# A change to a kernel

A Trainium2 kernel in raw Bass. Each change is traced through the code before it is run; then its result is given, and at the end why.

## The inputs

From the reference program:

~~~python
D_MODEL = 1024
BATCH = 1
SEQ = 512
DEPTH = 1
DA_HEADS = 4
DA_HEAD_DIM = 64
DA_V_DIM = 2 * DA_HEAD_DIM
DA_QK_WIDTH = DA_HEADS * 2 * DA_HEAD_DIM
DA_WIDTH = DA_HEADS * DA_V_DIM
Q_BLOCK = 128
HB_HEADS = 4
HB_HEAD_DIM = 64
HB_WIDTH = HB_HEADS * HB_HEAD_DIM
MAX_NEG_LOGIT = 80.0
GC_HEADS = 4
GC_KEY_DIM = 32
GC_VAL_DIM = 64
GC_KEY_WIDTH = GC_HEADS * GC_KEY_DIM
GC_WIDTH = GC_HEADS * GC_VAL_DIM
GC_GATE_RANK = 16
GC_GATE_NORMALIZER = 16.0
CHUNK = 64
N_BRANCH = 3
D_FF = 4 * D_MODEL
N_MOD = 6
EPS = 1e-6
IN_SIZES = (DA_QK_WIDTH, DA_QK_WIDTH, DA_WIDTH,
            HB_WIDTH, HB_WIDTH, HB_WIDTH, HB_WIDTH, HB_WIDTH,
            GC_KEY_WIDTH, GC_KEY_WIDTH, GC_WIDTH, GC_WIDTH,
            GC_GATE_RANK, GC_GATE_RANK,
            N_BRANCH * D_MODEL)
D_IN = (2 * DA_QK_WIDTH + DA_WIDTH + 5 * HB_WIDTH + 2 * GC_KEY_WIDTH + 2 * GC_WIDTH
        + 2 * GC_GATE_RANK + N_BRANCH * D_MODEL)
DEPTH_2 = 2
N_MIXERS = 2
N_ATTN_LAYERS = (DEPTH_2 + 1) // 2
def setup_inputs(seed=0):
    out = dict(first_inputs(seed))
    for name, value in second_inputs(seed + 1).items():
        if name != "x":
            out[name + "_2"] = value
    return out
def setup_inputs(seed=0):
    import zlib
    import numpy as np
    out = dict(_drawn_inputs(seed))
    spreads = {}
    factors = {'diff_lambda': 2.667,
     'diff_subln_g': 3.711,
     'hgrn_norm_g': 6.04,
     'gla_gate_b': 8.0,
     'gla_norm_g': 7.155,
     'sgu_ln_g_2': 3.682,
     'sgu_ln_b_2': 21.902,
     'ffn_conv_b_2': 3.491,
     'sgu_b_s_2': 4.88}
    for name, (base, spread) in spreads.items():
        noise = np.random.default_rng([zlib.crc32(name.encode()), seed]).standard_normal(out[name].shape)
        drawn = base * np.exp(spread * noise) if base else spread * noise
        out[name] = __import__('jax').numpy.asarray(drawn.astype(out[name].dtype))
    for name, factor in factors.items():
        out[name] = (out[name] * factor).astype(out[name].dtype)
    return out
~~~

## The kernel

This version passes the check below. Parts that the changes do not touch are left out, as marked.

~~~python
import concourse.bass as bass
from concourse import mybir
F32 = mybir.dt.float32
F32R = mybir.dt.float32r
U8 = mybir.dt.uint8
ALU = mybir.AluOpType
ACT = mybir.ActivationFunctionType
AX = mybir.AxisListType.X
ADD, SUB, MUL, MAX, MIN = ALU.add, ALU.subtract, ALU.mult, ALU.max, ALU.min
T = 512
# ... lines 11 to 17 stand in the diff
        u.append((tag, [(w, k, n) for k, n in parts], c))
    full = [(0, 8)]
    for i in range(8):
        cols("ada_w", "ada", full, [(256 * i, 256)])
    cols("w_in", "cqk", full, [(2816, 256)])
# ... lines 23 to 68 left out
    def ffn(i):
        wi, wo = f"ffn_w_in_2.{i}", f"ffn_w_out_2.{i}"
        pair(wi, lambda t: cols(wi, "fi", full, [(128 * t, 128), (2816 + 128 * t, 128)]), 1, wo, [8, 8, 6])
# ... lines 72 to 96 left out
NM = sum(w for _, w in MIXC)
def build(nc, wts, xt, vec, mixc, masks, distw, wst, bsr, out, spill):
# ... lines 99 to 101 left out
    sems = {e: nc.alloc_semaphore(f"s_{e.lower()}") for e in lists}
# ... lines 103 to 111 left out
    def op(e, fn, *waits, inc=True):
        if inc:
            count[e] += 1
        lists[e].append((list(flat(waits)), fn, (sems[e], 1) if inc else None))
        return (e, count[e]) if inc else None
    def dma(e, name, dst, src, *waits):
        if name not in sems:
            sems[name] = nc.alloc_semaphore(f"d_{name}")
            dcount[name] = 0
        dcount[name] += 16
        lists[e].append((list(flat(waits)), lambda g: g.dma_start(dst, src), (sems[name], 16)))
        return (name, dcount[name])
    def pe(fn, *w, inc=True):
        return op("PE", fn, *w, inc=inc)
    def act(o, i, f, *w, **k):
        return op("ACT", lambda g: g.activation(o, i, f, **k), *w)
    def tt(o, a, b, f, *w, e="DVE"):
        return op(e, lambda g: g.tensor_tensor(o, a, b, f), *w)
    def ts(o, a, s1, s2, f1, f2, *w, e="DVE"):
        return op(e, lambda g: (g.tensor_scalar(o, a, s1, s2, f1, f2) if f2 else g.tensor_scalar(o, a, s1, None, f1)), *w)
    def stt(o, a, s, b, f1, f2, *w):
        return op("DVE", lambda g: g.scalar_tensor_tensor(out=o, in0=a, scalar=s, in1=b, op0=f1, op1=f2), *w)
# ... lines 134 to 139 left out
    def mm(o, l, r, st, sp, *w, inc=False):
        return pe(lambda g: g.matmul(o, l, r, start=st, stop=sp), *w, inc=inc)
# ... lines 142 to 151 left out
    MOD = at("MOD", o, [48]); o += 192
    AM = at("AM", o, [8]); o += 32
    AF = at("AF", o, [8]); o += 32
    CC = at("CC", o, [8]); o += 32
    SC = at("SC", o, [64]); o += 256
    LB = at("LB", o, [24]); o += 96
    EPSC = at("EPSC", o, [1]); o += 32
# ... lines 159 to 165 left out
    WH = [at(f"WH{i}", o + 8 * KB * i, [2048], F32R) for i in range(2)]; o += 16 * KB
    WL = [at(f"WL{i}", o + 8 * KB * i, [2048], F32R) for i in range(2)]; o += 16 * KB
    R = at("R", o, [T]); o += 2 * KB
    SQ = at("SQ", o, [T]); o += 2 * KB
# ... lines 170 to 172 left out
    PS = nc.alloc_psum_tensor("PS", [128, 8, T], F32)
    def v(name, j=0, n=1):
        a, w = VOFF[name]
        return V[:, a + j:a + j + n]
    ident, ones, bones = v("ident", 0, 128), v("ones", 0, 128), v("bones", 0, 128)
# ... lines 178 to 183 left out
    raw_free = [None, None]
    w_free = [[None], [None]]
# ... lines 186 to 193 left out
    def load(i):
        nk, n = unit_size(units[i])
        src = wts[offs[i]:offs[i] + 128 * nk * n].rearrange("(p n) -> p n", p=128)
        landed[i] = dma("SP", f"raw{i}" if i < NF else f"raw{i % 2}", slot(i)[:, 0:nk * n], src,
                        None if i < NF else raw_free[i % 2])
    def split(i):
        s = nsplit[0] % 2
        nsplit[0] += 1
# ... lines 202 to 207 stand in the diff
        i = pending[0]
        N = unit_size(units[i])[0] * unit_size(units[i])[1]
        r = RAW[i % 2]
# ... lines 211 to 220 stand in the diff
        while pending:
            part()
    def ready(j):
        if j < len(units) and loaded[0] == j and (j < NF or (j - NF in done if j < NF + 2 and j - NF < 2 else j - 2 in done)):
            load(j)
# ... lines 226 to 235 left out
    def unit(tag, late=False):
        i = cur[0]
        assert units[i][0] == tag, (units[i][0], tag)
        cur[0] += 1
        if units[i][0] != "ada":
            used[0] += 1
            if i not in made:
                ahead(i)
        if not late:
            ahead(i)
        flush()
        if not late:
            ready(i + 2)
            ready(i + 3)
        return i
# ... lines 251 to 253 left out
    bank_free = [None] * 8
# ... lines 255 to 267 left out
    def gemm(b, i, c0, ks, xs, xtok, start=True, stop=True):
        s, tok, n = w_tiles(i)
        for q, k in enumerate(ks):
            wh = WH[s][:, k * n + c0:k * n + c0 + 128]
            wl = WL[s][:, k * n + c0:k * n + c0 + 128]
            xh, xl = xs[q]
            o_ = PS[:, b, 0:T]
            f = start and q == 0
            l = q == len(ks) - 1
            mm(o_, wh, xh, f, False, bank_free[b] if f else None, need(tok, k, n, N_(i), q == 0), xtok[q])
            mm(o_, wh, xl, False, False)
            t = mm(o_, wl, xh, False, stop and l, inc=l)
        return t
    def gemm_nat(b, half, i, tb, ks, start=True, stop=True):
        s, tok, n = w_tiles(i)
# ... lines 283 to 294 left out
    def free_w(i, t):
        w_free[made[i][0]] = [t]
    K8 = list(range(8))
    def project(tag, evict, tiles=2, xs=None, xtok=None, ks=K8):
        i = unit(tag)
        for m in range(tiles):
            b = bank()
            t = gemm(b, i, 128 * m, ks, xs or H, xtok or h_tok)
            free_w(i, t)
            bank_free[b] = evict(m, PS[:, b, :], t)
# ... lines 305 to 340 left out
    def project_nat_wide(tag, evict):
# ... lines 342 to 348 left out
        for g in range(2):
            free_w(i, t[3])
            bank_free[b[2 * g]] = bank_free[b[2 * g + 1]] = evict(g, PS[:, b[2 * g]:b[2 * g] + 2, 0:256], [t[2 * g], t[2 * g + 1]])
    def project_nat(tag, evict):
        i = unit(tag)
        for g in range(2):
# ... lines 355 to 357 left out
            free_w(i, t)
            bank_free[b] = evict(g, PS[:, b, :].rearrange("p (t n) -> p t n", t=2), t)
    def hilo(hi, lo, src, *w, e="DVE"):
        a = act(hi, src, ACT.Copy, *w)
        b_ = tt(lo, src, hi.bitcast(F32), SUB, a, *w, e=e)
        return [a, b_]
# ... lines 364 to 374 left out
    def sumsq(src, k, *w):
        if k == 0:
            st["ss"] = act(SS[:, :], src, ACT.Square, st["ss"], *w)
            return
# ... lines 379 to 385 stand in the diff
        return t
    def sumsq_pe(src, k, *w):
        n, buf = ("ss", SS) if k % 2 else ("sq", SQ)
# ... lines 389 to 394 stand in the diff
        bank_free[b] = t2
        return act(dst, dst, ACT.Exp, t2, scale=-0.5)
# ... lines 397 to 404 stand in the diff
            if k % 2 == 0:
                a = stt(tm, xs[k], A(k), R[:, :], MUL, MUL, r, t0_free[s], xtok[k])
                rr.append(a)
                if B is not None:
                    a = act(tm, tm, ACT.Identity, a, bias=B(k))
            else:
                a = tt(tm, xs[k], R[:, :], MUL, r, t0_free[s], xtok[k], e="POOL")
                rr.append(a)
                if B is not None:
                    a = act(tm, tm, ACT.Identity, a, scale=A(k), bias=B(k))
                else:
                    a = act(tm, tm, ACT.Copy, a, scale=A(k))
            tk = hilo(HHI[:, k, :], HLO[:, k, :], tm, a, h_free[0], e="POOL" if k % 4 == 1 else "DVE")
            t0_free[s] = tk
            h_tok[k] = tk
        st["r"] = rr
    h_free = [None]
    def merge(*streams):
        live = [[g, n, 0] for g, n in streams]
        while live:
            x = min(live, key=lambda q: q[2] / q[1])
            try:
# ... lines 427 to 434 stand in the diff
            pass
    vt = dma("ACT", "vec", V[:, :], vec)
    XO = P0
    X = at("X", XO, [8, T])
    xt_tok = dma("ACT", "x", X[:, :, :], xt.rearrange("p (k t) -> p k t", k=8))
    x_tok = [xt_tok] * 8
    et = op("DVE", lambda g: g.memset(EPSC[:, :], EPS))
    ct = act(CC[:, :], v("c", 0, 8), ACT.Silu, vt)
    Xk = [X[:, k, :] for k in range(8)]
    m1, folds = [], []
    def ada_end(i, t):
        if i >= NF:
            raw_free[i % 2] = [t]
        elif i < 2:
            raw_free[i] = [t]
# ... lines 450 to 465 stand in the diff
            ac = T0[a // 2][:, 256 * (a % 2):256 * (a % 2) + 256]
            t = ts(ac, r[:, 0:256], CC[:, 0:1], None, MUL, None, landed[i], ct)
            for k in range(1, 8):
                t = stt(ac, r[:, k * 256:k * 256 + 256], CC[:, k:k + 1], ac, MUL, ADD, t)
            folds.append((a, ac, t))
        ada_end(i, t)
# ... lines 472 to 484 stand in the diff
    OA = at("OA", q0, [4, 2, T], F32R)
    G3 = [at(f"G3{i}", q0 + 4 * KB * i, [2, T]) for i in range(3)]
    VA = at("VA", q0 + 16 * KB, [4, 512])
    VB = at("VB", q0 + 24 * KB, [4, 256])
# ... lines 489 to 496 left out
    PC = at("PC", q0 + 68 * KB, [2, T])
    GC = at("GC", q0 + 72 * KB, [2, T])
    t_ = q0 + 76 * KB
    MC = at("MC", t_, [NM]); t_ += 4 * NM
    MASK = at("MASK", t_, [896], U8); t_ += 1024
    RST, DIST = MC[:, 0:512], MC[:, 512:1408]
    f = t_
    Am = at("Am", f, [T]); f += 2 * KB
    DD = [at(f"DD{i}", f + 2 * KB * i, [T]) for i in range(2)]; f += 4 * KB
    QL = [at(f"QL{i}", f + 2 * KB * i, [T]) for i in range(2)]; f += 4 * KB
    KL = [at(f"KL{i}", f + 2 * KB * i, [T]) for i in range(2)]; f += 4 * KB
    SCT = [at(f"SCT{i}", f + 2 * KB * i, [T]) for i in range(2)]; f += 4 * KB
    KH = at("KH", f, [T]); f += 2 * KB
    KN = at("KN", f, [4, 128]); f += 2 * KB
    ST = at("ST", f, [4, 64]); f += KB
    TD = at("TD", f, [8]); f += 64
    LWT = at("LWT", q0 + 8 * KB, [LW])
    MF = at("MF", q0 + 12 * KB, [896])
    lwt = dma("ACT", "lw", LWT[:, :], mixc[:, NM:NM + LW], x_dead)
    mixt = [dma("ACT", "mixc", MC[:, :], mixc[:, 0:NM], x_dead), cp(MASK[:, 0:896], MF[:, :], dma("ACT", "masks", MF[:, :], masks, x_dead), x_dead)]
# ... lines 517 to 521 left out
    def ev_cqk(m, ps, t):
        s, tm = tmp()
        a = act(tm, ps, ACT.Copy, t, t0_free[s], scale=(32.0 ** -0.5 if m == 0 else 1.0))
        for P in range(2):
            for h2 in range(2):
                for d in range(2):
                    r = 64 * h2 + 32 * d
                    tk = dup(s, 32 * (2 * P + h2), 32, QKC[r:r + 32, P, m, :], f"dup{s}", a, x_dead)
# ... lines 530 to 539 left out
    project("lr", ev_lr, tiles=1)
    s, tk = lr["t"]
    zc = []
    for P in range(2):
        b = 7
        t = mm(PS[:, b, :], LWT[0:32, 128 * P:128 * P + 128], T0[s][0:32, :], True, True, tk, lwt, bank_free[b], inc=True)
        zz = ts(PC[:, P, :], PS[:, b, :], v("gbias", P), None, ADD, None, t, x_dead)
        bank_free[b] = zz
        zc.append(zz)
    t0_free[s] = t
    def ev_nat(dst, e, tok, *wx):
        def f(g, ps, t):
            tk = cp(dst(g), ps, t, *wx, e=e)
            tok.append(tk)
# ... lines 554 to 556 left out
    project_nat("cv", ev_nat(lambda g: VC[:, 2 * g:2 * g + 2, :], "DVE", vc_tok, x_dead))
    g_tok = {}
    def eg(tag, G):
        def f(m, ps, t):
            g_tok[tag, m] = act(G[:, m, :], ps, ACT.Silu, t, x_dead)
# ... lines 562 to 575 stand in the diff
    lb_ = lambda j: LB[:, 4 * j:4 * j + 4]
    a = tt(lb_(0), l0, l0, SUB, vt)
    a = act(lb_(0), lb_(0), ACT.Exp, a)
    b1 = recip(lb_(1), lb_(0), a)
    a = tt(lb_(2), lb_(1), lb_(0), MUL, b1)
    lb = tt(lb_(3), lb_(2), lb_(2), SUB, a)
    omlb = ts(lb_(4), lb_(3), -1.0, 1.0, MUL, ADD, lb)
    L = lambda j: LWT[:, 256 + 64 * j:256 + 64 * j + 64]
    a = tt(L(0), L(0), L(1), MUL, lwt)
# ... lines 585 to 591 stand in the diff
    gsub = ts(SC[:, 3:4], v("subln"), 1.0 - LAM_INIT, None, MUL, None, vt)
    def projections():
        nonlocal g3_free
        def ev_bq(m, ps, t):
            s, tm = tmp()
            a = act(tm, ps, ACT.Silu, t, t0_free[s])
            b_ = ts(tm, tm, 0.125, None, MUL, None, a)
            for h2 in range(2):
                for d in range(2):
                    tk = dup(s, 64 * h2, 64, QB[64 * d:64 * d + 64, 2 * m + h2, :], f"dup{s}", b_, x_dead)
# ... lines 602 to 604 left out
        for p in range(2):
            def ez(m, ps, t):
                z_tok[p, m] = cp(ZB[:, 2 * p + m, :], ps, t, x_dead)
                return z_tok[p, m]
            yield from project_g("bz", ez)
            yield
        for p in range(2):
            if p == 0:
                yield from project_g("bq", ev_bq)
            else:
                yield from project_nat_g("bv", ev_nat(lambda g: VB[:, 2 * g:2 * g + 2, :], "DVE", vb_tok, x_dead))
            yield
            zt = [z_tok[p, 0], z_tok[p, 1]]
            Z, K_ = ZB[:, 2 * p:2 * p + 2, :], KBt[:, 2 * p:2 * p + 2, :]
            TA, TB, TC = [g_[:, :, :] for g_ in G3]
            sg = act(K_, Z, ACT.Sigmoid, zt, x_dead, scale=-1.0)
            yield
            for q in range(2):
                kb_tok[2 * p + q] = ts(K_[:, q, :], K_[:, q, :], lb_(4)[:, 2 * p + q:2 * p + q + 1], None, MUL, None, sg, omlb)
            a1 = act(TA, Z, ACT.Abs, zt, g3_free)
            a2 = act(TA, TA, ACT.Exp, a1, scale=-1.0)
            yield
            a3 = act(TA, TA, ACT.Ln, a2, bias=1.0)
# ... lines 628 to 633 left out
            la = tt(Z, Z, TC, ADD, mn, m_)
            x1 = act(TB, TB, ACT.Exp, u2)
            x2 = act(TC, TC, ACT.Exp, la, scale=-1.0)
# ... lines 637 to 643 left out
            la = tt(Z, Z, TB, ADD, ln, la)
            g3_free = [la]
            for q in range(2):
                h = 2 * p + q
                pz[h] = op("DVE", lambda g, h=h: g.tensor_tensor_scan(ZB[:, h, :], RST, ZB[:, h, :], 0.0, MUL, ADD), la, mixt)
            yield
        yield from project_g("bg", eg("bg", GB))
        yield
        for i in range(2):
            yield from project_nat_g("av", ev_nat(lambda g: VA[:, 2 * g:2 * g + 2, 256 * i:256 * i + 256], "ACT", va_tok, x_dead))
            yield
        for i in range(2):
            for n, tag in enumerate(("aq", "ak")):
                def e(m, ps, t):
                    qk_tok[n, 2 * i + m] = cp(QK[:, 2 * i + m, n, :], ps, t, x_dead, g3_free, e="ACT" if n else "DVE")
                    return qk_tok[n, 2 * i + m]
                yield from project_g(tag, e)
                yield
    qk_tok = {}
    fr = {"A": None, "D": [None, None], "Q": [None, None], "S": [None, None], "KH": None, "KN": None, "ST": None, "TD": None}
    nl = [0]
    nlb = [0]
    def recur(q, k, P, qtok, ktok, ptok, heads, sgn, selb, self_, sc, vt_, vtok):
        sgc, fsel, bsel = v(sgn), v(self_), v(selb)
        P3 = P.rearrange("p (c t) -> p c t", c=4)
        A3 = Am[:, :].rearrange("p (c t) -> p c t", c=4)
        a0 = ts(Am[:, :], P, fsel, None, MUL, None, ptok, fr["A"])
        atok = stt(A3[:, :, 1:128], P3[:, :, 0:127], bsel, A3[:, :, 1:128], MUL, ADD, a0)
# ... lines 672 to 674 left out
        xs = {7: (q, k, [qtok, ktok], None)}
# ... lines 676 to 678 left out
            return m, nbk, lambda a: a.rearrange("p (b m) -> p b m", b=nbk)
        def differ(lv):
            if lv >= 7:
                return
            j = nl[0] % 2
# ... lines 684 to 690 stand in the diff
            if lv >= 7:
                return
            j, t = xs[lv]
            m, nbk, blocks = level(lv)
            D = blocks(DD[j][:, :])
            x1 = act(D[:, :, 0:m], D[:, :, 0:m], ACT.Exp, t, scale=-sc)
            x2 = act(D[:, :, m:2 * m], D[:, :, m:2 * m], ACT.Exp, t, scale=sc)
            xs[lv] = (j, x1, x2)
        def scale(lv):
            if lv >= 7:
                return
            j, x1, x2 = xs[lv]
            m, nbk, blocks = level(lv)
            D, Qo, Ko = blocks(DD[j][:, :]), blocks(QL[j][:, :]), blocks(KL[j][:, :])
# ... lines 705 to 711 stand in the diff
            xs[lv] = (QL[j][:, :], KL[j][:, :], et, j)
        def products(lv, x):
            qq, kk, et, j = x
            out = []
            for n, (r0, nr, vc, o0) in enumerate(heads):
                b = 4 + nlb[0] % 2
                nlb[0] += 1
                for c in range(4):
                    cs = slice(128 * c, 128 * c + 128)
                    t = mm(PS[:, b, cs], kk[r0:r0 + nr, cs], qq[r0:r0 + nr, cs], True, True, et, bank_free[b], inc=(c == 3))
                if j is not None:
                    fr["Q"][j] = t
                out.append((b, t))
            return out
        def collect(lv, x):
            for n, (b, t) in enumerate(x):
                if lv == 0:
                    s = cp(SCT[n][:, :], PS[:, b, :], t, fr["S"][n])
                else:
                    mk = MASK[:, 128 * (lv - 1):128 * lv].unsqueeze(1).to_broadcast([128, 4, 128])
                    s = op("DVE", lambda g, mk=mk, b=b, n=n: g.copy_predicated(
                        SCT[n][:, :].rearrange("p (c t) -> p c t", c=4), mk,
                        PS[:, b, :].rearrange("p (c t) -> p c t", c=4)), t, last[n], mixt)
# ... lines 735 to 741 left out
        scale(0)
# ... lines 743 to 781 left out
        bank_free[b] = kn
        yield
        for c in range(4):
            for r0, nr, vc, o0 in heads:
                t = mm(PS[r0:r0 + nr, b, 64 * c:64 * c + 64], KN[:, c, r0:r0 + nr], vt_[:, c, vc:vc + 64], True, True,
                       kn, vtok, inc=True)
# ... lines 788 to 791 left out
        for r0, nr, vc, o0 in heads:
            hf = nr // 2
            for r, cc in ((slice(r0, r0 + hf), [0, 1, 2, 3]), (slice(r0 + hf, r0 + nr), [3, 2, 1, 0])):
                z = op("DVE", lambda g, r=r, cc=cc: g.memset(ST[r, cc[0], :], 0.0), fr["ST"])
                s = cp(ST[r, cc[1], :], U[r, cc[0], :], t, fr["ST"])
                s = stt(ST[r, cc[2], :], ST[r, cc[1], :], TD[r, cc[1]:cc[1] + 1], U[r, cc[1], :], MUL, ADD, s, d0)
                s = stt(ST[r, cc[3], :], ST[r, cc[2], :], TD[r, cc[2]:cc[2] + 1], U[r, cc[2], :], MUL, ADD, s)
                su += [z, s]
        bank_free[b] = su
        fr["TD"] = [xk, xq, su]
        yield
        for n, (r0, nr, vc, o0) in enumerate(heads):
            for c in range(4):
                cs = slice(128 * c, 128 * c + 128)
                mm(PS[o0:o0 + 64, 7, cs], vt_[:, c, vc:vc + 64], SCT[n][:, cs], True, False, last[n], vtok, bank_free[7])
                t = mm(PS[o0:o0 + 64, 7, cs], ST[r0:r0 + nr, c, :], EQ[r0:r0 + nr, cs], False, True, qh, su, inc=(c == 3))
            fr["S"][n] = t
        fr["D"][jq] = t
        fr["ST"] = t
        fr["out"] = t
        yield
    def branch_out(ps, n, w_, g, gate, gtok, dst, t, ob, *w, cb=6):
# ... lines 814 to 817 left out
        tq, r = rstd(tm, w_, n, R[:, :], a, b=cb)
        t2 = stt(tm, ps, g, R[:, :], MUL, MUL, r, tq)
        bank_free[ob] = t2
        st["r"] = t2
        yield
        if gate is not None:
            t2 = tt(tm, tm, gate, MUL, t2, gtok, e="POOL")
        k = hilo(dst[0], dst[1], tm, t2, *w, e="POOL")
        t0_free[s] = k
        held.remove(s)
# ... lines 828 to 833 stand in the diff
            ob_tok["c", P] = yield from branch_out(PS[:, 7, :], 64, bones, v("gnorm"), GC[:, P, :], g_tok["cg", P],
                                        (OC[:, P, 0, :], OC[:, P, 1, :]), fr["out"], 7, fr["out"])
            yield
    def hgrn():
        for u in range(2):
            for h2 in range(2):
                h = 2 * u + h2
                yield from recur(QB[:, h, :], KBt[:, h, :], ZB[:, h, :], qb_tok[u], kb_tok[h], pz[h],
                                 [(0, 128, 64 * h, 64 * h2)], "sgnh", "bh", "fh", 1.0, VB, vb_tok)
            ob_tok["b", u] = yield from branch_out(PS[:, 7, :], 64, bones, v("hnorm"), GB[:, u, :], g_tok["bg", u],
                                        (OB[:, u, 0, :], OB[:, u, 1, :]), fr["out"], 7, fr["out"])
            yield
# ... lines 846 to 848 left out
    def attention():
# ... lines 850 to 853 left out
        for h in range(4):
            slope = 2.0 ** (-8.0 * (h + 1) / 4)
            wts_tok = []
            for qb in range(4):
                pr = []
                for i in range(2):
                    t = mm(PS[:, i, :], QK[64 * i:64 * i + 64, h, 0, 128 * qb:128 * qb + 128], QK[64 * i:64 * i + 64, h, 1, :],
                           True, True, qk_tok[0, h], qk_tok[1, h], bank_free[i], inc=True)
# ... lines 862 to 864 left out
                for i in range(2):
                    d_ = DIST[:, 384 - 128 * qb:896 - 128 * qb]
                    s = stt(SB[i][:, :], d_, -8.0 * slope, PS[:, i, :], MUL, ADD, pr[i], mixt, sb_free[i], gla_dead)
# ... lines 868 to 895 left out
    def ada_g(a, w):
        i = unit("ada", late=True)
        r = slot(i)
        ac = SQ[:, 256 * (a % 2):256 * (a % 2) + 256]
# ... lines 900 to 908 left out
        for m in range(2):
            t = mm(PS[:, 2, m:m + 1], ac[:, 128 * m:128 * m + 128], ones[:, 0:1], True, True, t, bank_free[2], inc=True)
        sq_free[a % 2] = t
        st["sq"] = t
        mod_tok[0] = bank_free[2] = tt(MOD[:, 2 * a:2 * a + 2], PS[:, 2, 0:2], v("ada_b", 2 * a, 2), ADD, t, vt)
# ... lines 914 to 916 left out
    def gates():
        a = 8
        sg = [None, None]
        for j in range(4):
            for g in range(3):
                def e(m, ps, t):
                    s = 2 + m
                    c = act(T0[s][:, :], ps, ACT.Copy, t, t0_free[s])
                    spilled[g, 2 * j + m] = dma("SP", f"spill{m}", spill[8 * g + 2 * j + m], T0[s][:, :], c)
                    t0_free[s] = spilled[g, 2 * j + m]
                    return c
                i = cur[0]
                ready(i + 1)
                ready(i + 2)
                P = project_g("gate", e)
                next(P)
                yield
                next(P)
                yield
                for _ in range(2 if g == 0 else 1):
                    for _ in ada_g(a, x_dead):
                        next(P)
                        yield
                    a += 1
# ... lines 941 to 949 stand in the diff
    ring[0] = list(range(7))
    t0_ring[0] = [0, 1, 2, 3]
    ME = at("ME", q0 + 16 * KB, [8, 2, T], F32R)
    GT = [[at(f"GT{p}{i}", q0 + 64 * KB + 2 * KB * (6 * p + i), [T]) for i in range(6)] for p in range(2)]
    GT.append(T0 + [at(f"GT2{i}", q0 + 88 * KB + 2 * KB * i, [T]) for i in range(2)])
    X = at("X2", q0 + 92 * KB, [8, T])
    Xk = [X[:, k, :] for k in range(8)]
# ... lines 957 to 959 left out
    def reload(j):
        for i in range(6):
            g, m = i // 2, i % 2
            gtk[j, i] = dma("SP", f"gr{j % 3}{i}", GT[j % 3][i][:, :], spill[8 * g + 2 * j + m], spilled[g, 2 * j + m],
# ... lines 964 to 971 left out
    for j in range(4):
        i = unit("up")
# ... lines 974 to 976 left out
        for m in range(2):
            ts_ = []
            for g, (ks, xs, xk) in enumerate((([0, 1, 2, 3], ox, [oa[h] for h in range(4)]),
# ... lines 980 to 982 left out
                t = gemm(b, i, 128 * m, ks, xs, xk)
# ... lines 984 to 1001 left out
    x_tok = [None] * 8
    for j in range(4):
        def eo(m, ps, t):
            k = 2 * j + m
            x_tok[k] = stt(Xk[k], ps, MOD[:, 16 + k:17 + k], Xk[k], MUL, ADD, t, xl, m2)
            sumsq(Xk[k], k, x_tok[k])
            return x_tok[k]
# ... lines 1009 to 1020 left out
    UP = [at(f"UP{i}", q0 + 32 * KB * i, [8, 2, T], F32R) for i in range(2)]
    TQ = [at(f"TQ{i}", q0 + 64 * KB + 2 * KB * i, [T]) for i in range(4)]
# ... lines 1023 to 1025 left out
    def mlp_in(p):
        for i in range(4):
            def e1(m, ps, t):
                n = 2 * i + m
                a_, b_ = TQ[n % 2][:, :], TQ[2 + n % 2][:, :]
                x = act(a_, ps, ACT.Relu, t, tq_free[n % 2], alldone, me_tok)
                y = tt(b_, a_, a_, MUL, x, tq_free[2 + n % 2], me_tok)
                tq_free[n % 2] = y
                up_tok[p, n] = hilo(UP[p % 2][:, n, 0, :], UP[p % 2][:, n, 1, :], b_, y, up_free[p % 2])
                tq_free[2 + n % 2] = up_tok[p, n]
                return x
            (project_wide if p == 0 and i == 0 else project)("w1", e1)
            yield
    def mlp_out(p):
        xs = [(UP[p % 2][:, n, 0, :], UP[p % 2][:, n, 1, :]) for n in range(8)]
        for j in range(4):
            def e2(m, ps, t):
                k = 2 * j + m
                x_tok[k] = stt(Xk[k], ps, MOD[:, 40 + k:41 + k], Xk[k], MUL, ADD, t, x_tok[k], h_tok[7], m2)
                if p == 3:
                    sumsq(Xk[k], k, x_tok[k])
                return x_tok[k]
            project("dn", e2, xs=xs, xtok=[up_tok[p, n] for n in range(8)])
# ... lines 1049 to 1052 left out
    r = rstd_at(sumsq_end(), 7, 1024, R[:, :])
    for k in range(8):
        x_tok[k] = stt(Xk[k], Xk[k], v("gfin", k), R[:, :], MUL, MUL, r, x_tok[k])
        sums = sumsq_pe(Xk[k], k, x_tok[k])
    st["r"] = x_tok[7]
# ... lines 1058 to 1070 stand in the diff
        return s, list(x_tok)
    norm_to_h(sums, Xk, x_tok, lambda k: v("n_mpre", k))
    Q2 = at("Q2", q0, [8, T])
    K2 = at("K2", q0 + 16 * KB, [4, T])
    V2 = at("V2", q0 + 24 * KB, [4, 256])
# ... lines 1076 to 1080 left out
    dwt = dma("ACT", "dw", DW[:, :, :], distw.rearrange("p (n k) -> p n k", n=4), prev)
    k2_tok = {}
    def ek(m, ps, t):
        a = act(KS[:, m, :], ps, ACT.Identity, t, prev, bias=v("bk", m))
        for h2 in range(2):
            for d in range(2):
                tk = dma("ACT", f"kdup{m}", K2[64 * d:64 * d + 64, 2 * m + h2, :], KS[64 * h2:64 * h2 + 64, m, :], a, prev)
# ... lines 1088 to 1091 left out
    def evv(g, ps, t):
        tk = tt(V2[:, 2 * g:2 * g + 2, :], ps, v("bv", 0, 256).unsqueeze(1).to_broadcast([128, 2, 256]), ADD, t, prev)
# ... lines 1094 to 1096 left out
    o2_tok = [None] * 8
    q2_tok = {}
    ring[0] = [5, 6]
    def q_proj(j):
        def eq(m, ps, t):
            k = 2 * j + m
            q2_tok[k] = act(Q2[:, k, :], ps, ACT.Identity, t, prev, bias=v("bq", k))
# ... lines 1104 to 1114 left out
    def softmax2(h):
        g = h // 4
        r0 = 64 * (h % 2)
        S = S2[h % 2]
# ... lines 1119 to 1131 left out
        bank_free[0] = bank_free[1] = s
# ... lines 1133 to 1149 left out
    def out2(h, w):
        g = h // 4
        r0 = 64 * (h % 2)
        S = S2[h % 2]
        for n in range(4):
            for part in range(2):
# ... lines 1156 to 1158 left out
                t = pe(lambda g_, n=n, part=part, c=c: g_.transpose(
                    PS[:, 2 + c // 4, 128 * (c % 4):128 * (c % 4) + 128], S[:, n, 128 * part:128 * part + 128], ident),
                    w, bank_free[2], bank_free[3], inc=(c == 7))
        f2["s"][h % 2] = t
        pt = act(PT[:, 1:8, :], PS[:, 2:4, :].rearrange("p b (c t) -> p (b c) t", c=4)[:, 1:8, :], ACT.Copy, t, f2["pt"])
        bank_free[2] = bank_free[3] = pt
        yield
        for n in range(4):
            for part, kb in ((0, n - 1), (1, n)):
                if kb < 0:
                    continue
                t = mm(PS[r0:r0 + 64, 4, 128 * n:128 * n + 128], V2[:, kb, 64 * g:64 * g + 64], PT[:, 2 * n + part, :],
                       part == 0 or n == 0, part == 1, pt, v2_tok, bank_free[4], inc=(part == 1))
        f2["pt"] = t
        if h % 2:
# ... lines 1174 to 1177 left out
            o2_tok[k] = hilo(O2[:, k, 0, :], O2[:, k, 1, :], tm, c, prev, e="POOL")
            t0_free[s_] = o2_tok[k]
        yield
    pend = []
    def heads2(hs):
        for h in hs:
            for n, _ in enumerate(softmax2(h)):
                yield
                if n == 1 and pend:
                    yield from pend.pop()
            pend.append(out2(h, f2["w"]))
    run(q_proj(0))
# ... lines 1190 to 1198 stand in the diff
            k = 2 * j + m
# ... lines 1200 to 1206 stand in the diff
            def e(m, ps, t):
                k = 2 * j + m
                if first:
                    y_tok[k] = cp(Yk[k], ps, t, y_tok[k], y_dead)
                else:
                    y_tok[k] = tt(Yk[k], ps, Yk[k], ADD, t, y_tok[k])
                if last:
                    sumsq(Yk[k], k, y_tok[k])
# ... lines 1215 to 1221 stand in the diff
        TG = [at(f"TG{L_}{i}", q0 + 64 * KB + 2 * KB * i, [T]) for i in range(4)]
        tg_free = [None] * 4
        uf_free = [prev, prev]
        pieces = [8, 8, 6]
        toks = {}
        def inner(p):
            toks[p] = []
            for n in range(pieces[p]):
                j = sum(pieces[:p]) + n
                got = {}
                def e(m, ps, t):
                    G = TG[j % 4][:, :]
                    if m == 0:
                        cw = lambda r: v("cw", 66 * L_ + 22 * r + j)
                        a_ = ts(G, ps, cw(2), v("cb", 22 * L_ + j), MUL, ADD, t, tg_free[j % 4], prev)
                        a_ = stt(G[:, 1:T], ps[:, 0:T - 1], cw(1), G[:, 1:T], MUL, ADD, a_)
                        a_ = stt(G[:, 2:T], ps[:, 0:T - 2], cw(0), G[:, 2:T], MUL, ADD, a_)
                        got["g"] = act(G, G, ACT.Gelu_apprx_tanh, a_)
                        return a_
                    a_ = tt(G, ps, G, MUL, t, got["g"])
                    x = hilo(UF[p % 2][:, n, 0, :], UF[p % 2][:, n, 1, :], G, a_, uf_free[p % 2])
                    tg_free[j % 4] = x
                    toks[p].append(x)
                    return a_
                (project_wide if p == 0 and n == 0 else project)("fi", e)
                yield
        def outer(p):
            xs = [(UF[p % 2][:, n, 0, :], UF[p % 2][:, n, 1, :]) for n in range(pieces[p])]
            if p == 2:
# ... lines 1251 to 1257 stand in the diff
    VV = at("VV", q0, [4, 3072])
    US = [at(f"US{i}", q0 + 48 * KB + 4 * KB * i, [2, T], F32R) for i in range(4)]
    WS = at("WS", q0 + 64 * KB, [8, 128])
    RSB = at("RSB", q0 + 68 * KB, [8, 128])
    BSB = at("BSB", q0 + 72 * KB, [8, 128])
    QS = [R[:, 128 * i:128 * i + 128] for i in range(4)]
    wst_tok = dma("ACT", "ws", WS[:, :, :], wst.rearrange("p (g t) -> p g t", g=8), prev)
    cz = []
    def row_sums():
        for g in range(8):
            cz.append(op("POOL", lambda e, g=g: e.affine_select(out=WS[:, g, :], in_=WS[:, g, :], compare_op=ALU.is_ge,
                                                                fill=0.0, base=0, pattern=[[1, 128]], channel_multiplier=-1), wst_tok))
        tk = [bst]
        for hh in range(2):
            for g in range(4):
                t = mm(PS[:, 6, 128 * g:128 * g + 128], ones, WS[:, 4 * hh + g, :], True, True, cz, bank_free[6], inc=True)
# ... lines 1274 to 1276 left out
    bst = dma("ACT", "bs", BSB[:, :, :], bsr.rearrange("p (g t) -> p g t", g=8), prev)
    vv_tok = [[] for _ in range(4)]
    for j in range(12):
# ... lines 1280 to 1287 left out
        if j % 2:
            s6 = j // 2
            for tb in range(4):
                vv_tok[tb] = [op("DVE", lambda e_, tb=tb, s6=s6: e_.bn_stats(BNS[:, tb, 6 * s6:6 * s6 + 6],
# ... lines 1292 to 1307 left out
    def mix(j):
# ... lines 1309 to 1311 left out
        for c in range(4):
            t2 = mm(PS[:, b, 128 * c:128 * c + 128], VV[:, c, 128 * j:128 * j + 128], WS[:, g, :], True, True,
                    vn[c, 0 if j < 3 else 1], cz, bank_free[b], inc=(c == 3))
        s_s, tm = tmp()
        x = stt(tm.rearrange("p (c t) -> p c t", c=4), PS[:, b, :].rearrange("p (c t) -> p c t", c=4), v("lng", j),
                QS[q].unsqueeze(1).to_broadcast([128, 4, 128]), MUL, ADD, t2, c_, t0_free[s_s])
        bank_free[b] = x
        qs_free[q] = x
        mixed[j] = (s_s, tm, x)
    for p in range(6):
        tk = []
        for i in range(2):
            ui = unit("su")
            for m in range(2):
                j = 4 * p + 2 * i + m
                b = bank()
                t = gemm(b, ui, 128 * m, K8, H, h_tok)
                mix(j)
                free_w(ui, t)
# ... lines 1331 to 1334 left out
                x = tt(tm, U, tm, MUL, x, a_, e="POOL")
# ... lines 1336 to 1340 left out
        xs = [(US[n][:, 0, :], US[n][:, 1, :]) for n in range(4)]
        if p == 5:
            h_free[0] = [("PE", count["PE"])]
            ring[0] = list(range(4))
        us_free = [down(xs, tk, p == 0, p == 5)] * 4
# ... lines 1346 to 1353 stand in the diff
            for waits, fn, inc in lists[e]:
                need = {}
                for s, n in waits:
                    need[s] = max(need.get(s, 0), n)
                for s, n in need.items():
                    if seen.get(s, 0) < n:
                        g.wait_ge(sems[s], n)
                        seen[s] = n
                ins = fn(g)
# ... lines 1363 to 1369 stand in the diff
        @block.tensor
        def _(g):
            emit("PE", g)
        @block.scalar
# ... lines 1374 to 1376 left out
        def _(g):
            emit("DVE", g)
        @block.gpsimd
        def _(g):
            emit("POOL", g)
def kernel(**inputs):
    import numpy as np
    import concourse.bacc as _bacc
    from concourse import mybir as _mybir
    from concourse.bass_utils import run_bass_kernel_spmd as _run
    I = {k: np.asarray(a) for k, a in inputs.items()}
# ... lines 1388 to 1399 left out
        parts.append(np.concatenate(r, axis=1).reshape(-1))
# ... lines 1401 to 1446 left out
    xt = I["x"][0].T.reshape(8, 128, T).transpose(1, 0, 2).reshape(128, 8 * T)
# ... lines 1448 to 1459 left out
~~~

## The check

Each version is built for the chip and then run in the instruction-level simulator with its race detector on. The run must end, and the outputs must be finite and agree with the reference within bounds. A version can fail by a data race, a semaphore race, a deadlock, NaN or inf, wrong values, a read of memory that it has not written, or a refusal by the build. The simulator fills memory that was never written with NaN and refuses most reads of bytes that still belong to an earlier tile. The race detector takes semaphore waits and drains, with what follows from them, as order. Queue order serves between TensorE's matmuls and transposes, except in the row-tile case below; on another engine it does not order a compute instruction's write after an earlier compute instruction's read, whatever the distance. It also counts as data races, when nothing orders them, two engines on one PSUM bank and 32-partition quadrant, reads included; two matmuls from different row tiles of one tiling mode into one bank and quadrant; and two Pool instructions in which different Q7 cores both read or both write the same 16 partitions, the cores being counted from each operand's start partition. A wait on an engine's compute instruction covers its earlier compute instructions. Most reads of SBUF or PSUM bytes last written under another tensor's name are refused, padding included.

## Change 1, to the kernel above

~~~diff
--- before.py
+++ after.py
@@ -11,7 +11,11 @@
 EPS = 1e-6
 LAM_INIT = 0.2
 KB = 1024
-STEPS = []
+KE = "DVE"
+DE = "DVE"
+WA = (77, 110)
+WB = (142, 72, 130)
+LQ = ()
 def unit_order():
     u = []
     def cols(w, tag, parts, c):
@@ -202,6 +206,7 @@
         made[i] = (s, [], unit_size(units[i])[1])
         pending.append(i)
     pending = []
+    mixing = [False]
     def part():
         if not pending:
             return
@@ -211,10 +216,10 @@
         s, tok, n = made[i]
         a, b = N // 4 * len(tok), N // 4 * (len(tok) + 1)
         t = act(WH[s][:, a:b], r[:, a:b], ACT.Copy, landed[i], w_free[s] if not tok else None)
-        t2 = tt(WL[s][:, a:b], r[:, a:b], WH[s][:, a:b].bitcast(F32), SUB, t, w_free[s] if not tok else None, e="POOL")
+        t2 = tt(WL[s][:, a:b], r[:, a:b], WH[s][:, a:b].bitcast(F32), SUB, t, w_free[s] if not tok else None, e="DVE" if mixing[0] and len(tok) in LQ else "POOL")
         tok.append([t, t2])
         if len(tok) == 4:
-            raw_free[i % 2] = [t2]
+            raw_free[i % 2] = [q[1] for q in tok]
             pending.pop(0)
             done.add(i)
     def flush():
@@ -379,7 +384,10 @@
         st["last"] = act(SQ[:, :], src, ACT.Square, st["sq"], *w)
         if k < 7:
             st["sq"] = st["ss"] = tt(SS[:, :], SS[:, :], SQ[:, :], ADD, st["last"], st["ss"], e="POOL")
+    def ln_table():
+        act(SC[:, 63:64], EPSC[:, 0:1], ACT.Ln, et)
     def sumsq_end():
+        ln_table()
         mm(PS[:, 7, :], ones, SS[:, :], True, False, bank_free[7], st["ss"])
         t = mm(PS[:, 7, :], ones, SQ[:, :], False, True, st["last"], inc=True)
         st["ss"] = st["sq"] = t
@@ -389,6 +397,8 @@
         a = act(buf[:, :], src, ACT.Square, st[n], *w)
         t = mm(PS[:, 7, :], ones, buf[:, :], k == 0, k == 7, a, bank_free[7] if k == 0 else None, inc=True)
         st[n] = t
+        if k == 7:
+            ln_table()
         return t
     def rstd_at(t, b, n, dst):
         t2 = act(dst, PS[:, b, :], ACT.Ln, t, st["r"], scale=1.0 / n, bias=EPSC[:, 0:1])
@@ -397,8 +407,8 @@
     def rstd(src, w_, n, dst, *w, b=6):
         t = mm(PS[:, b, :], w_, src, True, True, bank_free[b], *w, inc=True)
         return t, rstd_at(t, b, n, dst)
-    def norm_to_h(sums, xs, xtok, A, B=None, A2=None):
-        r = rstd_at(sums, 7, 1024, R[:, :])
+    def norm_to_h(sums, xs, xtok, A, B=None, ready_=False):
+        r = sums if ready_ else rstd_at(sums, 7, 1024, R[:, :])
         rr = []
         for k in range(8):
             s, tm = tmp()
@@ -427,8 +437,6 @@
                 next(x[0])
                 x[2] += 1
             except StopIteration:
-                if STEPS is not None:
-                    STEPS.append(x[2])
                 live.remove(x)
     def run(g):
         for _ in g:
@@ -450,16 +458,22 @@
         else:
             w_free[(i - 2) % 2].append(t)
         done.add(i)
+    def place(a, m, n=1):
+        c = m + (2 if a == 7 else 0)
+        return PS[:, min(a, 6), c:c + n]
     def ada_out(a, t):
-        m1.append(tt(MOD[:, 2 * a:2 * a + 2], PS[:, a, 0:2], v("ada_b", 2 * a, 2), ADD, t, vt))
-        bank_free[a] = m1[-1]
+        m1.append(tt(MOD[:, 2 * a:2 * a + 2], place(a, 0, 2), v("ada_b", 2 * a, 2), ADD, t, vt))
+    for k in range(8):
+        sumsq(Xk[k], k, xt_tok, et)
     for a in range(8):
+        if a == 6:
+            r0 = rstd_at(sumsq_end(), 7, 1024, R[:, :])
         i = unit("ada")
         r = slot(i)
         if a in (0, 3, 6):
             for m in range(2):
                 for k in range(8):
-                    t = mm(PS[:, a, m:m + 1], r[:, k * 256 + m * 128:k * 256 + m * 128 + 128], CC[:, k:k + 1],
+                    t = mm(place(a, m), r[:, k * 256 + m * 128:k * 256 + m * 128 + 128], CC[:, k:k + 1],
                            k == 0, k == 7, landed[i], ct, inc=(k == 7))
             folds.append((a, None, t))
         else:
@@ -472,13 +486,12 @@
     for a, ac, t in folds:
         if ac is not None:
             for m in range(2):
-                t = mm(PS[:, a, m:m + 1], ac[:, 128 * m:128 * m + 128], ones[:, 0:1], True, True, t, inc=True)
+                t = mm(place(a, m), ac[:, 128 * m:128 * m + 128], ones[:, 0:1], True, True, t, inc=True)
         ada_out(a, t)
     t0_free = [list(m1)] * 4
-    for k in range(8):
-        xs0 = sumsq_pe(Xk[k], k, xt_tok, et)
+    bank_free[0:7] = [list(m1)] * 7
     am = stt(AM[:, :], MOD[:, 8:16], 1.0, v("gmix", 0, 8), ADD, MUL, m1)
-    norm_to_h(xs0, Xk, [[am, xt_tok]] * 8, lambda k: AM[:, k:k + 1], lambda k: MOD[:, k:k + 1])
+    norm_to_h(r0, Xk, [[am, xt_tok]] * 8, lambda k: AM[:, k:k + 1], lambda k: MOD[:, k:k + 1], True)
     x_dead = h_tok[7]
     q0 = P0
     QK = at("QK", q0, [4, 2, T])
@@ -562,14 +575,6 @@
             return g_tok[tag, m]
         return f
     project("cg", eg("cg", GC))
-    TA2 = G3[0][:, :, :]
-    a1 = act(TA2, PC[:, :, :], ACT.Abs, zc, x_dead)
-    a2 = act(TA2, TA2, ACT.Exp, a1, scale=-1.0)
-    a3 = act(TA2, TA2, ACT.Ln, a2, bias=1.0)
-    la = stt(PC[:, :, :], PC[:, :, :], 0.0, TA2, MIN, SUB, a3)
-    pc = []
-    for P in range(2):
-        pc.append(op("DVE", lambda g, P=P: g.tensor_tensor_scan(PC[:, P, :], RST, PC[:, P, :], 0.0, MUL, ADD), la, mixt))
     w2s_read = t
     qb_tok, z_tok, kb_tok, pz = {}, {}, {}, {}
     l0 = v("lbl", 0, 4)
@@ -585,7 +590,7 @@
     b_ = tt(L(2), L(2), L(3), MUL, lwt)
     a = op("DVE", lambda g: g.reduce_sum(SC[:, 0:1], L(0), AX), a)
     b_ = op("DVE", lambda g: g.reduce_sum(SC[:, 1:2], L(2), AX), b_)
-    g3_free = [la, w2s_read, a, b_]
+    g3_free = [w2s_read, a, b_]
     a = act(SC[:, 0:2], SC[:, 0:2], ACT.Exp, a, b_)
     a = tt(SC[:, 2:3], SC[:, 0:1], SC[:, 1:2], SUB, a)
     lam = ts(SC[:, 2:3], SC[:, 2:3], LAM_INIT, None, ADD, None, a)
@@ -684,7 +689,7 @@
             nl[0] += 1
             m, nbk, blocks = level(lv)
             ref = blocks(P)[:, :, m - 1:m].to_broadcast([128, nbk, 2 * m])
-            t = tt(blocks(DD[j][:, :]), blocks(Am[:, :]), ref, SUB, atok, ptok, fr["D"][j], e="POOL")
+            t = tt(blocks(DD[j][:, :]), blocks(Am[:, :]), ref, SUB, atok, ptok, fr["D"][j], e=DE)
             areaders.append(t)
             xs[lv] = (j, t)
         def decay(lv):
@@ -705,7 +710,7 @@
             Qi, Ki = blocks(q), blocks(k)
             lo, hi = slice(0, m), slice(m, 2 * m)
             w = [qtok, ktok, fr["Q"][j]]
-            et = [tt(Ko, Ki, D, MUL, x1, x2, *w, e="POOL"),
+            et = [tt(Ko, Ki, D, MUL, x1, x2, *w, e=KE),
                   stt(Qo[:, :, lo], Qi[:, :, lo], bsel, D[:, :, lo], MUL, MUL, x1, *w),
                   stt(Qo[:, :, hi], Qi[:, :, hi], fsel, D[:, :, hi], MUL, MUL, x2, *w)]
             fr["D"][j] = et
@@ -828,6 +833,19 @@
         return k
     ob_tok = {}
     def gla():
+        pc = []
+        TA2 = G3[0][:, :, :]
+        t = act(TA2, PC[:, :, :], ACT.Abs, zc, x_dead)
+        t = act(TA2, TA2, ACT.Exp, t, scale=-1.0)
+        yield
+        t = act(TA2, TA2, ACT.Ln, t, bias=1.0)
+        yield
+        la = stt(PC[:, :, :], PC[:, :, :], 0.0, TA2, MIN, SUB, t)
+        assert not kb_tok
+        g3_free.append(la)
+        for P in range(2):
+            pc.append(op("DVE", lambda g, P=P: g.tensor_tensor_scan(PC[:, P, :], RST, PC[:, P, :], 0.0, MUL, ADD), la, mixt))
+        yield
         for P in range(2):
             yield from recur(QKC[:, P, 0, :], QKC[:, P, 1, :], PC[:, P, :], cqk[0], cqk[1], pc[P],
                              [(0, 64, 128 * P, 0), (64, 64, 128 * P + 64, 64)], "sgnc", "bc", "fc", 1.0 / 16.0, VC, vc_tok)
@@ -941,9 +959,11 @@
                 ahead(i)
                 yield from P
     mod_tok = {}
-    merge((gla(), 74), (projections(), 110))
+    mixing[0] = True
+    merge((gla(), WA[0]), (projections(), WA[1]))
     ring[0] = [3]
-    merge((hgrn(), 142), (attention(), 72), (gates(), 130))
+    merge((hgrn(), WB[0]), (attention(), WB[1]), (gates(), WB[2]))
+    mixing[0] = False
     m2 = mod_tok[0]
     h_free[0] = [("PE", count["PE"])]
     af = stt(AF[:, :], MOD[:, 32:40], 1.0, v("gmlp", 0, 8), ADD, MUL, m2)
@@ -1058,13 +1078,16 @@
     Y = at("Y", q0 + 76 * KB, [8, T])
     Yk = [Y[:, k, :] for k in range(8)]
     y_tok = [None] * 8
-    def post_norm(g, more):
+    outs = []
+    def post_norm(g, more, out_=None):
         r = rstd_at(sumsq_end(), 7, 1024, R[:, :])
         rr, s = [], None
         for k in range(8):
             a = stt(Yk[k], Yk[k], g(k), R[:, :], MUL, MUL, r, y_tok[k])
             rr.append(a)
             x_tok[k] = tt(Xk[k], Xk[k], Yk[k], ADD, a, x_tok[k], h_tok[k], e="DVE" if k in (2, 5, 7) else "POOL")
+            if out_ is not None:
+                outs.append(dma("SP", "out", out_[:, k, :], Xk[k], x_tok[k]))
             if more:
                 s = sumsq_pe(Xk[k], k, x_tok[k])
         st["r"] = rr
@@ -1190,9 +1213,19 @@
     for j in range(1, 4):
         merge((heads2(range(4 * j - 4, 4 * j)), 24), (q_proj(j), 10))
     h_free[0] = [("PE", count["PE"])]
-    run(heads2(range(12, 16)))
-    run(pend.pop())
     ox2 = [(O2[:, k, 0, :], O2[:, k, 1, :]) for k in range(8)]
+    def heads2_end():
+        yield from heads2(range(12, 16))
+        yield from pend.pop()
+    wo = {}
+    def wo_first():
+        wo["i"] = unit("wo")
+        for k in range(6):
+            assert o2_tok[k] is not None
+            for m in range(2):
+                gemm(5 + m, wo["i"], 128 * m, [k], [ox2[k]], [o2_tok[k]], start=(k == 0), stop=False)
+            yield
+    merge((heads2_end(), 26), (wo_first(), 8))
     ring[0] = list(range(7))
     for j in range(4):
         def eo(m, ps, t):
@@ -1200,7 +1233,13 @@
             y_tok[k] = ts(Yk[k], ps, v("bo", k), None, ADD, None, t, k2_tok[0], k2_tok[1])
             sumsq(Yk[k], k, y_tok[k])
             return y_tok[k]
-        project("wo", eo, xs=ox2, xtok=o2_tok)
+        if j:
+            project("wo", eo, xs=ox2, xtok=o2_tok)
+        else:
+            for m in range(2):
+                t = gemm(5 + m, wo["i"], 128 * m, [6, 7], ox2[6:8], o2_tok[6:8], start=False)
+                free_w(wo["i"], t)
+                bank_free[5 + m] = eo(m, PS[:, 5 + m, :], t)
     sums, y_dead = post_norm(lambda k: v("n_mpost", k), True)
     def down(xs, xtok, first, last):
         for j in range(4):
@@ -1215,7 +1254,7 @@
                 return y_tok[k]
             project("dn", e, xs=xs, xtok=xtok, ks=list(range(len(xs))))
         return [("PE", count["PE"])]
-    def ffn(L_):
+    def ffn(L_, out_=None):
         prev = [("PE", count["PE"])]
         norm_to_h(sums, Xk, x_tok, lambda k: v("n_fpre", 8 * L_ + k))
         UF = [at(f"UF{L_}{i}", q0 + 32 * KB * i, [8, 2, T], F32R) for i in range(2)]
@@ -1251,7 +1290,7 @@
                 h_free[0] = [("PE", count["PE"])]
             uf_free[p % 2] = down(xs, toks[p], p == 0, p == 2)
         pieces_(pieces, None, inner, outer)
-        return post_norm(lambda k: v("n_fpost", 8 * L_ + k), L_ == 0)
+        return post_norm(lambda k: v("n_fpost", 8 * L_ + k), L_ == 0, out_)
     sums, y_dead = ffn(0)
     prev = [("PE", count["PE"])]
     norm_to_h(sums, Xk, x_tok, lambda k: v("n_mpre", 8 + k))
@@ -1346,8 +1385,7 @@
     ring[0] = list(range(7))
     st["r"] = qs_free
     sums, y_dead = post_norm(lambda k: v("n_mpost", 8 + k), True)
-    ffn(1)
-    ot = dma("SP", "out", out.rearrange("p (k t) -> p k t", k=8), X[:, :, :], x_tok)
+    ffn(1, out.rearrange("p (k t) -> p k t", k=8))
     with nc.Block() as block:
         def emit(e, g):
             seen = {}
@@ -1363,7 +1401,7 @@
                 if inc:
                     ins.then_inc(*inc)
             if e == "SP":
-                g.wait_ge(sems[ot[0]], ot[1])
+                g.wait_ge(sems[outs[-1][0]], outs[-1][1])
         @block.sync
         def _(g):
             emit("SP", g)
~~~

### Trace

1. Hunks in order.
 - Constants: `STEPS` goes; `KE`, `DE`, `WA`, `WB`, `LQ=()` arrive.
 - `mixing` flag; `part()` picks the engine for the WL split; `raw_free` now holds all four split tokens.
 - `ln_table()` writes `SC[:,63:64]` on ACT, called in `sumsq_end` and at k==7 of `sumsq_pe`.
 - `norm_to_h` may take a ready R token.
 - `merge` no longer records steps.
 - Prologue: `place(a, m, n)` maps a=0..6 to bank a, columns 0-1, and a=7 to bank 6, columns 2-3. The sum of squares of X moves ahead of the ada loop through SS/SQ, with `r0` made from bank 7 before a=6. `bank_free[0:7]` is set to m1.
 - The PC log-sigmoid and scans move from straight code into `gla()`; `la` leaves the `g3_free` literal and is appended later.
 - `differ` and the K product in `scale` move from POOL to DVE.
 - Merge weights are named and `mixing` is toggled.
 - `post_norm` can issue eight output DMAs on SP, semaphore `out`.
 - The first wo unit is interleaved with the last heads, in banks 5 and 6, k=0..5, then finished with k=6,7.
 - `ffn(1, out)` replaces the single output DMA; the final wait uses `outs[-1]`.

2. `part()`: `len(tok) in LQ` with the empty tuple is always false, so the engine stays POOL. `raw_free[i % 2] = [q[1] for q in tok]` is four POOL tokens, a superset of the old `[t2]`. Each t2 waits for its ACT copy t, so both readers of raw are covered.

3. `ln_table`: ACT reads `EPSC[:,0:1]`, ordered by `et`, and writes SC column 63 of 64. Printed SC uses are columns 0 to 3. Both operands are SBUF `[128,1]` F32, legal on ACT. Nothing printed reads column 63. Ln of 1e-6 is finite.

4. Early sum of squares. k=0: ACT Square into SS, after `xt_tok` and `et`. k=1: ACT into SQ, then POOL adds into SS. k=7: SQ stays and `sumsq_end` multiplies SS (start) and SQ (stop) into bank 7, the second matmul waiting on `st["last"]`. The first waits on `st["ss"]`, the POOL add of k=6. `r0` is then an ACT Ln reading bank 7 and an ACT Exp into R. Does an ada product still use bank 7? `min(a, 6)` keeps a=7 out of it, so bank 7 holds only this sum, and `rstd_at` leaves `bank_free[7] = t2`. Closed.

5. The moved a=7 products. `folds` is appended in loop order 0,1,...,7. Entries 0, 3 and 6 have `ac` None; 1, 2, 4, 5 and 7 have an accumulator in T0. For a=6 the loop itself issues 16 matmuls into bank 6, columns 0 and 1, and t is the last PE token. The a=7 token t is the last DVE `stt` of its accumulation. All accumulations are issued on DVE before the fold loop begins.

6. Fold loop, trips by hand. a=0: DVE `tt` reads `PS[:,0,0:2]`. a=1: PE writes bank 1 columns 0 and 1, waiting for its DVE fold; DVE then reads bank 1. Through a=6 banks differ per trip, so up to there a PE write of the next trip never meets a DVE read of the previous one. a=5: the same on bank 5. a=6: no matmul; `ada_out(6, t)` puts on DVE a `tt` reading `place(6,0,2) = PS[:,6,0:2]`, waiting for PE's a=6 token and `vt`. a=7: `t = mm(place(a, m), ac[...], ones[:, 0:1], True, True, t, inc=True)` writes `PS[:,6,2:3]` with m=0, then `PS[:,6,3:4]` with m=1.

7. Is the a=7 matmul ordered after the DVE read of bank 6? Its only wait is t: for m=0 the DVE token of fold 7, for m=1 PE's own previous token. The fold-7 token is counted before any `ada_out` instruction on DVE, so reaching it says nothing about `ada_out(6)`. No `bank_free` or `m1` is passed. Is the read ordered after the write instead? `ada_out(6)` waits for PE's a=6 count, issued in the earlier loop; its DVE predecessor `ada_out(5)` waits for PE's a=5 fold matmul. Both counts lie below a=7's first matmul. `vt` is a DMA. So neither direction is ordered.

8. In time the two are close as well: when PE completes a=5, DVE runs `ada_out(5)` then `ada_out(6)`, while PE goes straight on to the a=7 matmuls, whose input is already complete. The columns are disjoint (0-1 against 2-3), but both cover all 128 partitions, hence all four quadrants. The Trainium skill's PSUM page states that TensorE writing and VectorE reading one bank and quadrant at once collide even at disjoint columns. Before the change a=7 shared bank 7 with no other ada product, so its matmuls needed no wait for another product's read.

9. Do `has_written` bits harm anything? The a=7 start clears bits of bank 6, but a=6's groups are complete and data is kept. Values would be right without the collision.

10. PC work in `gla()`: ACT writes `G3[0]` after `zc`, `x_dead`. Its user in `projections`, `a1` into TA, waits on `g3_free`, to which `g3_free.append(la)` adds the DVE token. The merge must reach that append first; `assert not kb_tok` guards it, since the `kb_tok` writes precede `a1` in projections with one yield before them. bz projections come first, so three gla yields precede. Closed.

11. `differ` and `scale` on DVE: operands are SBUF with the same token waits, and `areaders` and `fr["D"]` still carry returned tokens. Legal.

12. `wo_first`: k=0 starts banks 5 and 6 with `bank_free[b]`; k=1..5 use start False and stop False; k=6,7 finish with `start=False`. Printed attention work uses banks 0 to 4. The `o2_tok` assertion depends on step proportions; 26 against 8 makes k=0..5 late while heads 0..11 give k=0..5 already, apart from the pending head 11, consumed early in `heads2(range(12, 16))`.

13. Output: eight DMAs add 16 each, and SP waits for 128, the full total. Each source waits for `x_tok[k]`, and no later write to Xk follows.

14. Weighing: steps 5 to 8 give an unordered PE write and DVE read on bank 6 in the prologue, on every schedule and before any other doubtful place. The race detector is expected to report it as a PSUM bank conflict.

Verdict before the run: it fails with a data race (chance of passing: 5 in 100).

### Result

The version failed with a data race.

~~~text
PsumBankConflict: PSUM bank conflict (core 0): DVE READ(PS) and the earlier PE WRITE(PS) both use PSUM bank 6, partitions 0-31, and nothing orders them: the earlier instruction is PE instruction #59 and engine DVE is only synchronized with PE instructions through #58.
Prior Instruction I-788 :  PE Matmult wait:S[s_dve]>=41 out=[dt.float32@PS_set+3074:[[4096, 128], [1, 1]]] in=[dt.float32@V_49_set+128:[[1057, 128], [1, 1]], dt.float32@T03_73_set+256:[[512, 128], [1, 128]]] start_tensor_calc=True stop_tensor_calc=True tile_size=(128, 128) tile_position=(0, 0)  update:S[s_pe]++1
Current Instruction I-16108 : DVE TensorTensor out=[dt.float32@MOD_50_set+12:[[48, 128], [1, 2]]] in=[dt.float32@PS_set+3072:[[4096, 128], [1, 2]], dt.float32@V_49_set+404:[[1057, 128], [1, 2]]] op=AluOpType.add  update:S[s_dve]++1
~~~

## Trying a fix

Steps 6 to 8 found this fault. PE #59 is fold 7's m=0 matmul: PS+3074 is bank 6, column 2. The DVE read at PS+3072 into MOD+12 is `ada_out(6)`, synchronized only through fold 5's #58. The matmul waits only for `s_dve>=41`; it has to wait for `ada_out(6)`'s token.

~~~diff
--- before.py
+++ after.py
@@ -487,5 +487,5 @@
         if ac is not None:
             for m in range(2):
-                t = mm(place(a, m), ac[:, 128 * m:128 * m + 128], ones[:, 0:1], True, True, t, inc=True)
+                t = mm(place(a, m), ac[:, 128 * m:128 * m + 128], ones[:, 0:1], True, True, t, m1[-1] if a == 7 else None, inc=True)
         ada_out(a, t)
     t0_free = [list(m1)] * 4
~~~

At fold 7, `m1[-1]` is the DVE token of `ada_out(6)`, so both writes to bank 6 follow its read, and `ada_out(7)` already waits for them. No cycle arises: `ada_out(6)` needs only PE's earlier counts and `vt`. The two column pairs stay disjoint, so the values hold. The remaining risk is a second fault in the moved GLA work, the interleaved `wo` products or the split output; the printed waits there look complete. Chance of passing: 85 in 100.

The patched version passed the check.

The passing run confirms that ordering fold 7 behind `ada_out(6)` removes the conflict, and no second fault showed; the patched version was not run on a chip. It is a cure and keeps every hunk. Issuing the a=7 matmuls first and making `ada_out(6)` wait for them would also order the pair.

## Why change 1 failed

The deciding rule, stated in the check's terms and on the Trainium skill's PSUM page, is that two engines may not be on one bank and quadrant unordered. Before the change each ada product had its own bank, which kept these lines apart. That page measured TensorE write against VectorE read raising `PSUM_COLLISION`, even at disjoint columns, with colliding reads mostly wrong. On a chip the result can go wrong when the two overlap; this kernel was not run on one.

The trace in hindsight. Steps 6 to 8 decided it, and they hold: a wait for an operand can be met before the neighbouring read has run.

Step 12 makes a false statement: "26 against 8 makes k=0..5 late". `merge` picks the smallest ratio, so `wo_first` takes its k=0 step at ratio 0/8, near the start, and k=5 at 5/8. The conclusion survives, because `o2_tok` for k=0..4 was set by earlier merges and k=5 comes from the pending head 11.

The early sums of squares, the moved PC work, `wo_first` and the split output stand unaltered in the patched version, so the check accepts them together. No run tested one of them alone. Left-out lines behind steps 4, 10 and 12 were not traced.

To carry over. When a PSUM result moves into a bank that another result shares, check that its TensorE write and its later reads are ordered against every other engine's access to that bank and quadrant, even at disjoint columns; the write's wait for its own input may be met before those accesses run.
